# A change to a kernel

A Trainium2 kernel in Tile. Each change is traced through the code before it is run; then its result is given, and at the end why.

## The inputs

From the reference program:

~~~python
D_MODEL = 1024
BATCH = 1
SEQ = 256
DEPTH = 2
GRID_W = 64
CTX_LEN = 256
EPS = 1e-6
NEG_INF = -1e30
POOL_GROUPS = 4
POOL_GROUP_DIM = 128
POOL_DIM = POOL_GROUPS * POOL_GROUP_DIM
POOL_WINDOWS = (2, 4, 8, 16)
HEAD_DIM = 64
N_HEADS = 8
N_KV_HEADS = 2
GQA_GROUP = N_HEADS // N_KV_HEADS
Q_DIM = N_HEADS * HEAD_DIM
KV_DIM = N_KV_HEADS * HEAD_DIM
AB_IN_DIM = POOL_DIM + Q_DIM + 2 * KV_DIM
AB_OUT_DIM = POOL_DIM + Q_DIM
WINDOW = 128
BLOCK = 128
ROPE_THETA = 10000.0
GDN_HEADS = 8
GDN_HEAD_DIM = 128
GDN_DIM = GDN_HEADS * GDN_HEAD_DIM
CONV_K = 5
CHUNK = 64
GDN_IN_DIM = 4 * GDN_DIM + 4 * GDN_HEADS
D_FF = 2816
N_EXPERTS = 8
TOP_K = 2
D_EXPERT = 3584
kernel_name = 'hybrid_pool_swa_gdn_moe_dit'
_drawn_inputs = setup_inputs
def setup_inputs(seed: int = 0) -> dict:
    key = jax.random.key(seed)
    ks = jax.random.split(key, 40)
    f32 = jnp.float32
    D = D_MODEL
    def nrm(i, shape, scale):
        return jax.random.normal(ks[i], shape, f32) * scale
    def gain(i, n):
        return 1.0 + 0.05 * jax.random.normal(ks[i], (n,), f32)
    dt = jnp.exp(jax.random.uniform(ks[27], (2, GDN_HEADS), f32, minval=math.log(1e-3), maxval=math.log(1e-1)))
    dt_bias = dt + jnp.log(-jnp.expm1(-dt))
    return {
        'x': nrm(0, (BATCH, SEQ, D), 1.0),
        'c': nrm(1, (BATCH, D), 1.0),
        'ctx': nrm(2, (BATCH, CTX_LEN, D), 1.0),
        'c_ctx': nrm(3, (D,), 1.0),
        'l0_mod_w': nrm(4, (D, 6 * D), 0.5 * D ** -0.5),
        'l0_mod_b': nrm(5, (6 * D,), 0.02),
        'l0_mix_pre': gain(6, D),
        'l0_mix_post': gain(7, D),
        'l0_ffn_pre': gain(8, D),
        'l0_ffn_post': gain(9, D),
        'l0_w_in': nrm(10, (D, AB_IN_DIM), D ** -0.5),
        'l0_pool_w': nrm(11, (POOL_GROUPS, POOL_GROUP_DIM, POOL_GROUP_DIM), POOL_GROUP_DIM ** -0.5),
        'l0_pool_scale': gain(12, POOL_DIM),
        'l0_sinks': nrm(13, (N_HEADS,), 0.5),
        'l0_w_out': nrm(14, (AB_OUT_DIM, D), AB_OUT_DIM ** -0.5),
        'l0_ffn_w1': nrm(15, (D, D_FF), D ** -0.5),
        'l0_ffn_w3': nrm(16, (D, D_FF), D ** -0.5),
        'l0_ffn_w2': nrm(17, (D_FF, D), D_FF ** -0.5),
        'l1_mod_w': nrm(18, (D, 6 * D), 0.5 * D ** -0.5),
        'l1_mod_b': nrm(19, (6 * D,), 0.02),
        'l1_mix_pre': gain(20, D),
        'l1_mix_post': gain(21, D),
        'l1_ffn_pre': gain(22, D),
        'l1_ffn_post': gain(23, D),
        'l1_w_in': nrm(24, (D, GDN_IN_DIM), D ** -0.5),
        'l1_conv_w': nrm(25, (CONV_K, 3 * GDN_DIM), CONV_K ** -0.5),
        'l1_a_log': jnp.log(jax.random.uniform(ks[26], (2, GDN_HEADS), f32, minval=1.0, maxval=16.0)),
        'l1_dt_bias': dt_bias,
        'l1_out_norm': gain(28, GDN_HEAD_DIM),
        'l1_w_out': nrm(29, (GDN_DIM, D), GDN_DIM ** -0.5),
        'l1_router': nrm(30, (D, N_EXPERTS), D ** -0.5),
        'l1_moe_w1': nrm(31, (N_EXPERTS, D, D_EXPERT), D ** -0.5),
        'l1_moe_w3': nrm(32, (N_EXPERTS, D, D_EXPERT), D ** -0.5),
        'l1_moe_w2': nrm(33, (N_EXPERTS, D_EXPERT, D), D_EXPERT ** -0.5),
    }
def setup_inputs(seed=0):
    import zlib
    import numpy as np
    out = dict(_drawn_inputs(seed))
    spreads = {}
    factors = {'l0_sinks': 8.0, 'l1_mix_post': 2.87, 'l1_ffn_post': 4.36, 'l1_out_norm': 2.668}
    for name, (base, spread) in spreads.items():
        noise = np.random.default_rng([zlib.crc32(name.encode()), seed]).standard_normal(out[name].shape)
        drawn = base * np.exp(spread * noise) if base else spread * noise
        out[name] = jnp.asarray(drawn.astype(out[name].dtype))
    for name, factor in factors.items():
        out[name] = (out[name] * factor).astype(out[name].dtype)
    return out
~~~

## The kernel

This version passes the check below. Parts that the changes do not touch are left out, as marked.

~~~python
import math
from contextlib import ExitStack
import numpy as np
import concourse.bass as bass
import concourse.tile as tile
from concourse import mybir
from concourse._compat import with_exitstack
F32 = mybir.dt.float32
F32R = mybir.dt.float32r
I32 = mybir.dt.int32
BF16 = mybir.dt.bfloat16
AF = mybir.ActivationFunctionType
OP = mybir.AluOpType
AX = mybir.AxisListType
P = 128
D = 1024
KD = D // P
SEQ = 256
# ... lines 19 to 23 left out
FE = 3584
NCH = FE // 512
# ... lines 26 to 30 left out
NSM = 4
NLEAD = 3
NW = 28
NU = 10
NR = 6
# ... lines 36 to 47 left out
def _constants():
# ... lines 49 to 65 left out
    cols, at = [], 0
    for name, a in parts.items():
# ... lines 68 to 70 left out
        cols.append(a)
    return np.concatenate(cols, 1)
def _mixer_constants():
# ... lines 74 to 90 left out
    for g, w in enumerate((2, 4, 8, 16)):
        lo = np.clip(t - w // 2, 0, SEQ)
        hi = np.clip(t + w // 2, 0, SEQ)
        rc[g] = np.float32(1.0) / (hi - lo).astype(np.float32)
# ... lines 95 to 99 left out
def _layout(i):
# ... lines 101 to 127 left out
    for h0 in range(0, NH, 2):
        for c in (1, 2, 0, 3):
            for h in (h0, h0 + 1):
                at = c * NH * HD + h * HD
                blocks.append(w[:, at:at + HD].reshape(KD, P, HD).transpose(1, 0, 2))
                if c < 3:
                    taps.append(a["l1_conv_w"][:, at:at + HD].T)
# ... lines 135 to 141 left out
    for n in ("w1", "w3"):
        w_ = a["l1_moe_" + n].reshape(NE, 2, 4, P, NCH, 512).transpose(0, 4, 1, 3, 2, 5)
        o["moe" + n[1]] = w_.reshape(NE, NCH, 2, P, 2048)
    o["moe2"] = a["l1_moe_w2"].reshape(NE, NCH, 2, 2, P, D).transpose(0, 1, 2, 4, 3, 5).reshape(NE, NCH, 2, P, 2048)
    o["w_out1"] = a["l1_w_out"].reshape(4, 2, P, D).transpose(0, 2, 1, 3).reshape(4, P, 2048)
    return {k: np.ascontiguousarray(v) for k, v in o.items()}
class Ctx:
    pass
@with_exitstack
def trunk(ctx, tc, I, out, dbg=None, stop=None):
    nc = tc.nc
    dbg = dbg or {}
    V, S, G, TE = nc.vector, nc.scalar, nc.gpsimd, nc.tensor
    PSUM = bass.MemoryType.PSUM
    cp = ctx.enter_context(tc.tile_pool(name="cp", bufs=1))
    rawp = ctx.enter_context(tc.tile_pool(name="rawp", bufs=3))
    wp = ctx.enter_context(tc.tile_pool(name="wp", bufs=3))
# ... lines 159 to 165 left out
    def f(ap):
        return ap.bitcast(F32)
# ... lines 168 to 175 left out
        at, n = _CONST_COLS[name]
# ... lines 177 to 194 left out
        modc[l] = modc_
    colm = {}
    for l in ("l0", "l1"):
        colm_ = cp.tile([P, 6, KD, 2], F32, name=f"colm_{l}")
        colm[l] = colm_
    def load(src, pool=None):
        t = (pool or rawp).tile([P, 2048], F32, tag="raw", name="raw")
# ... lines 202 to 209 stand in the diff
    def mm3w(ps, ah, al, bh, bl, start, stop):
        TE.matmul(ps, ah, bh, start=start, stop=False)
        TE.matmul(ps, al, bh, start=False, stop=False)
        TE.matmul(ps, ah, bl, start=False, stop=stop)
    def mm3(ps, ah, al, bh, bl, start, stop):
        TE.matmul(ps, ah, bh, start=start, stop=False)
        TE.matmul(ps, ah, bl, start=False, stop=False)
        TE.matmul(ps, al, bh, start=False, stop=stop)
# ... lines 218 to 226 left out
        S.activation(r, ss, AF.Ln, bias=eps, scale=scale)
        S.activation(r, r, AF.Exp, scale=-0.5)
        return r
    def prenorm_row(x_, w2):
        ss = sp.tile([P, 2], F32, tag="ss2", name="ss2")
        xn = []
        for i in range(2):
            xn_ = w2()
            S.activation(xn_, x_[:, i * 512:(i + 1) * 512], AF.Square, accum_out=ss[:, i:i + 1])
            xn.append(xn_)
# ... lines 237 to 242 left out
    def to_hT(xns, r, ab, ps_of, name):
        A, B = ab
        both_ = hp.tile([P, KD, 2, SEQ], F32R, tag="hx", name=name + "x")
        hi, lo = both_[:, :, 0], both_[:, :, 1]
        hid[name, r] = hi, lo
        wide[name, r] = both_.rearrange("p k i t -> p k (i t)")
        for k2 in range(KD // 2):
            ps = ps_of()
            hf = w2()
            for j in range(2):
# ... lines 253 to 256 left out
                c = slice(j * SEQ, (j + 1) * SEQ)
                S.activation(hf[:, c], ps[:, c], AF.Identity, bias=B[:, k, r:r + 1], scale=A[:, k, r:r + 1])
            hs = hi[:, 2 * k2:2 * k2 + 2, :]
            hf = hf.rearrange("p (k t) -> p k t", k=2)
            S.activation(hs, hf, AF.Copy)
            V.tensor_sub(lo[:, 2 * k2:2 * k2 + 2, :], hf, f(hs))
# ... lines 263 to 265 left out
    def post_begin(ps, grow, ss, w2, junk_of=None):
        junk = (junk_of or w2)()
        S.activation(junk, ps, AF.Square, accum_out=ss)
# ... lines 269 to 271 left out
    def post_end(x_, tmps, ss):
# ... lines 273 to 275 left out
        for i, tmp in enumerate(tmps):
            xs = x_[:, i * 512:(i + 1) * 512]
            V.scalar_tensor_tensor(xs, tmp, r, xs, op0=OP.mult, op1=OP.add)
    def post_residual(x_, halves, grow, w2):
        ss = sp.tile([P, 2], F32, tag="ss2", name="ss2")
        tmps = [post_begin(ps, grow[i], ss[:, i:i + 1], w2) for i, ps in enumerate(halves)]
        post_end(x_, tmps, ss)
    xt = []
    for t in range(2):
        x_ = cp.tile([P, D], F32, name=f"x{t}")
        xt.append(x_)
    hp = ctx.enter_context(tc.tile_pool(name="hp", bufs=2))
# ... lines 288 to 292 left out
    S.activation(ce, cT, AF.Exp, scale=-1.0)
    V.tensor_scalar(ce, ce, 1.0, None, op0=OP.add)
# ... lines 295 to 297 left out
    for i in range(1):
        bt_ = cw.tile([P, 512], F32, name=f"bt{i}")
        G.memset(bt_, 0.0)
        bts.append(bt_)
    glast = cp.tile([P, D], F32, name="glast")
    def hT_tiles(n=T):
        hi, lo = [], []
        for i in range(2):
            both_ = hp.tile([P, 2, KD // 2, n], F32R, tag="hx", name="hh")
            hi.append(both_[:, 0])
            lo.append(both_[:, 1])
        return ([hi[k // 4][:, k % 4, :] for k in range(KD)], [lo[k // 4][:, k % 4, :] for k in range(KD)])
    WAIT = object()
    def flow(*lanes, lead=False):
        lanes = [[g_, rate, 0.0] for g_, rate in lanes]
        head = lanes[0]
        while lanes and not (lead and head not in lanes):
            moved = False
            for lane in list(lanes):
                lane[2] += lane[1]() if callable(lane[1]) else lane[1]
                while lane[2] >= 1:
                    r = next(lane[0], None)
# ... lines 320 to 331 left out
    gq = gqs.enter_context(tc.tile_pool(name="gq", bufs=2))
    l0 = ExitStack()
    xc = l0.enter_context(tc.tile_pool(name="xc", bufs=1))
    for t in range(2, 4):
        x_ = xc.tile([P, D], F32, name=f"x{t}")
        xt.append(x_)
    sinkb = xc.tile([P, 8], F32, name="sinkb")
    pools = xc.tile([P, 4], F32, name="pools")
    for t in range(4):
        src = I["x"] if t < 2 else I["ctx"]
        nc.sync.dma_start(xt[t], src[(t % 2) * P:(t % 2 + 1) * P, :])
# ... lines 343 to 351 left out
    def mod_load(l, j, load=load):
        return [load(I[l + "_mod"][j, s]) for s in range(2)]
    def mod_begin(l, j, load=load, raws=None):
        vec = j // 2
        raws = raws or mod_load(l, j, load)
        ps = psB()
        for k in range(KD):
            g = k % 4
            TE.matmul(ps[32 * g:32 * g + 32, :], cs[:, k, :], raws[k // 4][:, g * 512:(g + 1) * 512],
# ... lines 361 to 369 left out
    def mod_end(begun_):
        l, j, pt = begun_
        vec, half = j // 2, j % 2
        if vec in (2, 5):
            post = w2()
            src = I[l + "_post"][vec // 3:vec // 3 + 1, half * 512:(half + 1) * 512]
            nc.gpsimd.dma_start(post, src.to_broadcast([P, 512]))
            for r in range(2 if l == "l0" else 1):
                key = (l, vec, r)
                dst = glast[:, half * 512:(half + 1) * 512] if key == ("l1", 5, 0) else w2()
                rows.setdefault(key, []).append(dst)
# ... lines 381 to 383 left out
        else:
# ... lines 385 to 391 left out
            if vec in (1, 4):
# ... lines 393 to 395 left out
                ks = slice(half * 4, (half + 1) * 4)
                pre_b = pre[l][:, vec // 3, ks, None].to_broadcast([P, 4, 2])
                V.scalar_tensor_tensor(AB[l, vec // 3][0][:, ks], colm[l][:, vec, ks], 1.0, pre_b,
                                       op0=OP.add, op1=OP.mult)
    def mod_chunk(l, j, load=load, raws=None):
        mod_end(mod_begin(l, j, load, raws))
    begun = []
    def mod_next(l, j, load=load):
        begun.append(mod_begin(l, j, load))
        if len(begun) > 1:
            mod_end(begun.pop(0))
    def mod_rest():
        while begun:
            mod_end(begun.pop(0))
    rawx = l0.enter_context(tc.tile_pool(name="rawx", bufs=NX))
    turn0 = [0]
    def slab0(src):
        turn0[0] += 1
        return load(src, rawp if turn0[0] % (NX + 3) < 3 else rawx)
    hh, hl = hT_tiles()
    xnf = {}
    with ExitStack() as mx:
# ... lines 418 to 420 left out
        for k in range(KD):
            ps = psA()
            for t, xn in enumerate(xns):
# ... lines 424 to 426 left out
            xT.append(xT_)
# ... lines 428 to 462 left out
        def pool_mix(g, ps):
# ... lines 464 to 468 left out
            lo, hi, w = 0, 272, 1
            for s in range(g + 1):
                nx = mp.tile([P, 2, 272], F32, tag="us", name="us", bufs=2)
                if s == 0:
                    V.tensor_add(nx[:, :, 1:272], cur[:, :, 0:271], cur[:, :, 1:272])
                    lo = 1
                else:
                    h = w // 2
                    V.tensor_add(nx[:, :, lo + h:hi - h], cur[:, :, lo:hi - 2 * h], cur[:, :, lo + 2 * h:hi])
                    lo, hi = lo + h, hi - h
# ... lines 479 to 481 left out
            dT.append(dt_)
# ... lines 483 to 490 left out
        def block(ps, w, k0, k1):
            for k in range(k0, k1):
                c = slice(k * P, (k + 1) * P)
                mm3(ps, w[0][:, c], w[1][:, c], hh[k][:, :], hl[k][:, :], k == 0, k == KD - 1)
        def project():
            w = [split_w(raw_in[:, b * 1024:(b + 1) * 1024]) for b in range(2)]
# ... lines 497 to 500 left out
            kT.append(rope(ps[0]))
# ... lines 502 to 508 left out
            vrow.append(vr)
            yield True
            for s in (2, 3, 0, 1):
                raw = slab0(I["w_in"][s])
                if s == 3:
                    nc.sync.dma_start(poolw, I["pool_w"])
                for b in range(2):
                    w = split_w(raw[:, b * 1024:(b + 1) * 1024])
# ... lines 517 to 520 left out
                    else:
                        qT.append(rope(ps))
# ... lines 523 to 532 left out
                TE.matmul(ps, poolw[:, g, :], dT[g], start=True, stop=True)
                S.activation(ch[g][:, :], ps, AF.Copy, scale=pools[:, g:g + 1])
                V.scalar_tensor_tensor(cl[g][:, :], ps, pools[:, g:g + 1], f(ch[g][:, :]),
                                       op0=OP.mult, op1=OP.subtract)
                yield True
        def softmax(qt, kv):
            lat = qt < 2
            k0 = 0 if lat else SEQ
# ... lines 541 to 550 stand in the diff
            l4 = sp.tile([P, 4], F32, tag="l4", name="l4")
            mx_ = sp.tile([P, 4, 2], F32, tag="mx", name="mx")
            for g in range(4):
                h = 4 * kv + g
                n1 = nm[:, g:g + 1]
                ps = psA()
                TE.matmul(ps[:, :nk], qT[g][r64, qt * P:(qt + 1) * P], kT[0][r64, k0:], start=True, stop=True)
# ... lines 558 to 564 left out
                S.activation(prs[g][:, :nk], ps[:, :nk], AF.Exp, bias=n1, scale=0.125, accum_out=l4[:, g:g + 1])
# ... lines 566 to 571 left out
            for g in range(4):
                if g % 2:
                    S.activation(prs[g][:, :nk], prs[g][:, :nk], AF.Copy, scale=l4[:, g:g + 1])
                else:
                    V.tensor_scalar(prs[g][:, :nk], prs[g][:, :nk], l4[:, g:g + 1], None, op0=OP.mult)
            probs[qt, kv] = prs
            yield True
        probs = {}
        def read(qt):
# ... lines 581 to 584 left out
            for kt in range(nt):
                pT = []
                for kv in range(2):
# ... lines 588 to 595 left out
                    pT.append(pT_)
# ... lines 597 to 601 left out
            for g in range(4):
                c = slice(g * P, (g + 1) * P)
                q = slice(qt * P, (qt + 1) * P)
# ... lines 605 to 616 left out
        def soon(cond, gen):
            while not cond():
                yield WAIT
            yield from gen
        def chain(*gens):
            for g_ in gens:
                yield from g_
# ... lines 624 to 637 left out
        for n in range(2):
            for t in order:
                ys[t, n] = psA() if n == 0 else psB()
            for s in range(2):
                raw = slab0(I["w_out"][n, s])
                w = [split_w(raw[:, q * 1024:(q + 1) * 1024]) for q in range(2)]
                if n == 1 and s == 1:
                    early.append(mod_load("l0", 10, slab0))
                def product(t, q, kk):
                    k = 4 * s + 2 * q + kk
                    c = slice(kk * 512, (kk + 1) * 512)
                    tt = slice(t * P, (t + 1) * P)
                    mm3w(ys[t, n], ch[k][:, tt], cl[k][:, tt], w[q][0][:, c], w[q][1][:, c], k == 0, k == KD - 1)
                if s == 0:
                    for q in range(2):
                        for kk in range(2):
                            for t in order:
                                product(t, q, kk)
                else:
                    for t in order:
                        for q in range(2):
                            for kk in range(2):
                                product(t, q, kk)
# ... lines 661 to 670 left out
    by_pow.append(True)
    def ffn(half, acc_of, up_of, load, fill=lambda s: None):
        hi, hilo = hid["f", half][0], wide["f", half]
        acc = {}
        def up(s):
            g_ = w2()
            for b in range(2):
                raw = load(I["ffn13"][2 * s + b])
                hs = w2()
                for i in range(2):
                    ps2 = up_of()
                    wh, wl = split_w(raw[:, i * 1024:(i + 1) * 1024])
                    for k in range(KD):
                        c = slice(k * P, (k + 1) * P)
                        if k < KD - 1:
                            TE.matmul(ps2, wh[:, c], hilo[:, k], start=k == 0, stop=False)
                        TE.matmul(ps2[:, 0:SEQ], wl[:, c], hi[:, k], start=False, stop=False)
                        if k == KD - 1:
                            TE.matmul(ps2, wh[:, c], hilo[:, k], start=False, stop=True)
                    h_ = hs[:, i * SEQ:(i + 1) * SEQ]
                    S.activation(h_, ps2[:, SEQ:], AF.Copy)
                    V.tensor_add(h_, h_, ps2[:, 0:SEQ])
                ps = hs
                gs = g_[:, b * SEQ:(b + 1) * SEQ]
                sg = w2()[:, :SEQ]
                if half:
                    S.activation(sg, ps[:, :SEQ], AF.Silu)
                else:
                    S.activation(sg, ps[:, :SEQ], AF.Tanh, scale=0.5)
                    V.scalar_tensor_tensor(sg, sg, 1.0, ps[:, :SEQ], op0=OP.add, op1=OP.mult)
                V.tensor_mul(gs, sg, ps[:, SEQ:])
                yield True
            gh = gq.tile([P, 512], F32R, tag="gh", name="gh")
            gl = gq.tile([P, 512], F32R, tag="gl", name="gl")
            if half:
                S.activation(gh, g_, AF.Copy)
                V.tensor_sub(gl, g_, f(gh))
            else:
                S.activation(gh, g_, AF.Copy, scale=0.5)
                V.scalar_tensor_tensor(gl, g_, 0.5, f(gh), op0=OP.mult, op1=OP.subtract)
            parts.append((gh, gl))
        def down(s):
            raw = load(I["ffn2"][s])
            gh, gl = parts.pop(0)
            if not acc:
                for t in range(2):
                    for n in range(2):
                        acc[t, n] = acc_of()
            for q in range(2):
                fb = 2 * s + q
                wh, wl = split_w(raw[:, q * 1024:(q + 1) * 1024])
                for t in range(2):
                    for n in range(2):
                        tt = slice(q * SEQ + t * P, q * SEQ + (t + 1) * P)
                        c = slice(n * 512, (n + 1) * 512)
                        mm3w(acc[t, n], gh[:, tt], gl[:, tt], wh[:, c], wl[:, c], fb == 0, fb == FFB - 1)
            yield True
        parts = []
        for s in range(FFB // 2):
            yield from up(s)
            if s:
                yield from down(s - 1)
            fill(s)
        yield from down(FFB // 2 - 1)
        accs[half] = acc
    accs = {}
    def fill(s):
# ... lines 738 to 740 left out
        if s == 1:
            for _ in to_hT([xnf[0], xnf[1]], 0, AB["l0", 1], psB, "f"):
                pass
        if mods:
            mod_next(*mods.pop(0), slab0)
# ... lines 746 to 748 left out
    for _ in to_hT([xnf[2], xnf[3]], 1, AB["l0", 1], psB, "f"):
        pass
    begun.append(mod_begin("l0", 10, raws=early.pop()))
    post_end(xt[1], [tmps[1, 0], tmps[1, 1]], sss[1])
    def stream_hT(half, ps_of):
# ... lines 754 to 757 left out
        for t in range(2):
            xns.append(prenorm_row(xt[2 * half + t], w2))
            yield True
        yield from to_hT(xns, half, AB["l1", 0], ps_of, "j")
        ready_hT.append(half)
    ready_hT = []
    def until(cond):
        while not cond():
            yield WAIT
    def both(*gens):
        gens = list(gens)
        while gens:
            for g_ in list(gens):
                if next(g_, None) is None:
                    gens.remove(g_)
            yield True
    def after(*gens):
        for g_ in gens:
            yield from g_
    flow((ffn(1, psA, psB, slab0, fill), 1))
    down = ffn(0, psB, psA, load)
    flow((stream_hT(1, psA), 1), (down, R0), lead=True)
# ... lines 780 to 782 left out
    up = l1.enter_context(tc.tile_pool(name="up", bufs=NU, reuse_waits="tile", side="right"))
# ... lines 784 to 788 left out
    def u2():
        return up.tile([P, 512], F32, tag="u2", name="u2")
# ... lines 791 to 801 left out
    V.tensor_scalar(onorm, onorm, 0.5, None, op0=OP.mult)
# ... lines 803 to 805 left out
    raw = rawp.tile([P, 2048], F32, tag="raw", name="raw")
# ... lines 807 to 815 left out
    def col(i):
        return slice(i * P, (i + 1) * P)
    def decays(half):
        jh, jl = hid["j", half]
        ps = psA()
# ... lines 821 to 826 left out
        ps = psA()
# ... lines 828 to 840 left out
        S.activation(sgn, sgn, AF.Exp, scale=-1.0)
        S.activation(sgn, sgn, AF.Ln, bias=1.0)
# ... lines 843 to 849 left out
        ps = psA()
# ... lines 851 to 869 left out
    def blocks(p_, c, half, ps_of):
        jh, jl = hid["j", half]
        raw = load(I["w_qkvz"][p_, c])
        ps = ps_of()
        for h in range(2):
            wh, wl = split_w(raw[:, h * 1024:(h + 1) * 1024])
# ... lines 876 to 880 left out
        for ps in blocks(p_, c, half, ps_of):
# ... lines 882 to 894 left out
        S.activation(th, o, AF.Tanh, scale=0.5)
        V.scalar_tensor_tensor(o, th, 1.0, o, op0=OP.add, op1=OP.mult)
        ps = ps_of()
# ... lines 898 to 909 left out
        ps = ps_of()
# ... lines 911 to 915 left out
        active, at = [], 0
# ... lines 917 to 973 left out
        ps = psA()
# ... lines 975 to 980 left out
    def scores(u):
        g = decay[u.half]
        h0 = 2 * u.p
        u.P, u.QK = [], []
        for t in range(2):
# ... lines 986 to 994 left out
            def masked(dst, op):
                for d in range(2):
                    sg = 1 - 2 * d
# ... lines 998 to 1008 left out
            kk = psA()
# ... lines 1010 to 1013 left out
    def read_scores(u):
        for t in range(2):
            kk = psA()
# ... lines 1017 to 1021 left out
    def eliminate(us):
# ... lines 1023 to 1034 left out
        Y = w2()
# ... lines 1036 to 1054 left out
    def inverse(u, t):
        Pt = u.P[t].rearrange("p (s i) -> p s i", s=4)
        Ye = u2()
        for d in range(2):
            src = u.Y[t][d]
            src = (src[:, :, ::-1] if d == 0 else src)[:, :, None, :].to_broadcast([P, 2, 8, 16])
# ... lines 1061 to 1065 left out
        ps = psA()
# ... lines 1067 to 1071 left out
        ps = mm_heads(lambda i: Po[:, col(i)], lambda i: X[:, col(i)])
# ... lines 1073 to 1081 left out
        ps = psA()
        for i in range(4):
            TE.transpose(ps[:, col(i)], H[:, col(i)], ident)
        a, b = slice(0, 64), slice(64, 128)
# ... lines 1086 to 1090 left out
        ps = psA()
# ... lines 1092 to 1098 left out
        ps = psA()
# ... lines 1100 to 1107 left out
    def scan(u):
# ... lines 1109 to 1115 left out
        for step in range(2):
# ... lines 1117 to 1120 left out
            else:
                ps = mm_heads(lambda i: u.kT[:, ht(*tile_(i))], lambda i: st[:, col(i)])
                r = u2()
                for i in range(4):
                    h, t = tile_(i)
                    V.scalar_tensor_tensor(r[:, col(i)], ps[:, col(i)], g.neg_eg[:, i // 2, t, h0 + h:h0 + h + 1],
                                           u.vr[:, ht(h, t)], op0=OP.mult, op1=OP.add)
                rv = lambda i: r[:, col(i)]
                yield True
            ps = mm_heads(lambda i: Ti[tile_(i)[1]][:, col(i)], rv)
            last = lat and step == 1
            if not last:
                vs = u2()
                for d in range(2):
                    s = slice(256 * d, 256 * d + 256)
# ... lines 1136 to 1138 left out
            if lat:
                y = u2()
                S.activation(y, ps, AF.Copy)
                ps4 = mm_heads(lambda i: u.qT[:, ht(*tile_(i))], lambda i: st[:, col(i)])
                yield True
                ps5 = mm_heads(lambda i: u.QK[tt[i // 2]][:, col(i)], lambda i: y[:, col(i)])
                for d in range(2):
                    ot = u.o[:, 256 * tt[d]:256 * tt[d] + 256]
                    src = ps5[:, 256 * d:256 * d + 256]
                    if step == 0:
                        S.activation(ot, src, AF.Copy)
                    else:
                        V.tensor_add(ot, ot, src)
                    for h in range(2):
                        V.scalar_tensor_tensor(ot[:, col(h)], ps4[:, col(2 * d + h)], g.eg[:, d, tt[d], h0 + h:h0 + h + 1],
                                               ot[:, col(h)], op0=OP.mult, op1=OP.add)
            if not last:
                if step == 0:
                    ps = psA()
                    for i in range(4):
                        TE.transpose(ps[:, col(i)], u.kT[:, col(i)], ident)
                    kr = u2()
                    S.activation(kr, ps, AF.Copy)
                ps3 = mm_heads(lambda i: kr[:, ht(*tile_(i))], lambda i: vs[:, col(i)])
# ... lines 1163 to 1165 left out
                else:
                    for i in range(4):
                        h, t = tile_(i)
                        V.scalar_tensor_tensor(sn[:, col(i)], st[:, col(i)], g.cd[:, i // 2, t, h0 + h:h0 + h + 1],
                                               ps3[:, col(i)], op0=OP.mult, op1=OP.add)
# ... lines 1171 to 1174 left out
    def gated(u):
# ... lines 1176 to 1181 left out
        if not yhl:
            both_ = hp.tile([P, 2, KD, SEQ], F32R, tag="hx", name="yh")
            yhl.extend(both_[:, i] for i in range(2))
        yh, yl = yhl
        yield True
        on = u2()
        ps = psA()
        for t in range(2):
            for h in range(2):
                i = 2 * t + h
                S.activation(on[:, col(i)], u.o[:, col(i)], AF.Copy, scale=ss[:, i:i + 1])
                TE.transpose(ps[:, ht(h, t)], on[:, col(i)], ident)
        y = u2()
        V.scalar_tensor_tensor(y, ps, onorm, u.gate, op0=OP.mult, op1=OP.mult)
        hs = yh[:, 2 * u.p:2 * u.p + 2, :].rearrange("p k t -> p (k t)")
        S.activation(hs, y, AF.Copy)
        V.tensor_sub(yl[:, 2 * u.p:2 * u.p + 2, :].rearrange("p k t -> p (k t)"), y, f(hs))
# ... lines 1199 to 1229 left out
    def quad(i, half):
        us = []
        for p_ in (2 * i, 2 * i + 1):
# ... lines 1233 to 1237 left out
            us.append(u)
# ... lines 1239 to 1245 left out
    def pipe(gens):
        yield from staggered(gens, LAG)
        ended.append(True)
# ... lines 1249 to 1257 left out
    r1[0].home = dict(k=g2("gh"), P=g2("gl"), QK=x2)
    r1[1].home = dict(k=g2("gh"), P=x2, QK=x2 if NP > 5 else w2)
# ... lines 1260 to 1266 left out
        at = 2 * "kvqg".index(part[0])
# ... lines 1268 to 1270 left out
    def turned_logits(ps, src, first, last):
        tr = psA()
        for j in range(4):
            TE.transpose(tr[:, col(j)], src[:, col(j)], ident)
# ... lines 1275 to 1277 left out
        for j in range(4):
            TE.matmul(ps[:, 0:NE], T_[:, col(j)], rgain[:, (0 if first else 4) + j, :], start=first and j == 0,
                      stop=last and j == 3)
    def old_logits():
        V.tensor_mul(rgain, router, A1[:, :, 0:1].to_broadcast([P, KD, NE]))
        ps = psA()
# ... lines 1284 to 1287 left out
        for t in range(2):
            ps = psB()
            for n in range(2):
                for _ in turned_logits(ps, xt[t][:, n * 512:(n + 1) * 512], n == 0, n == 1):
                    pass
                yield True
            V.tensor_copy(lgold[:, t], ps[:, 0:NE])
    def output():
# ... lines 1296 to 1301 left out
        for s in range(4):
            yield from until(lambda: (r0 + r1)[s].step >= 5)
            raw = load(I["w_out1"][s])
            w = [split_w(raw[:, q * 1024:(q + 1) * 1024]) for q in range(2)]
            def product(t, n, q):
                k = 2 * s + q
                c = slice(n * 512, (n + 1) * 512)
                mm3w(acc[t, n], yhl[0][:, k, col(t)], yhl[1][:, k, col(t)], w[q][0][:, c], w[q][1][:, c],
# ... lines 1310 to 1322 left out
    flow((after(front(q0, lambda: True), back(q0), back(q1), back(r0), back(r1)), lambda: (RC, RC2)[0 in decay]),
# ... lines 1324 to 1326 left out
         (after(down, stream_hT(0, psB), decays(0)), RD),
# ... lines 1328 to 1332 left out
        return
    rw2 = ctx.enter_context(tc.tile_pool(name="rw2", bufs=NR, reuse_waits="tile", side="right"))
    turn = [0]
    spare = {}
    def slab(src):
        turn[0] += 1
        if turn[0] in spare:
# ... lines 1340 to 1351 stand in the diff
    raws0 = [slab(I[n][0, 0, 0]) for n in ("moe1", "moe3")]
    ready = [split_w(raws0[0][:, 0:1024])]
    grow = rows["l1", 2, 0]
    y = [Ctx(), Ctx()]
    def gained(t, n):
        S.activation(y[t].junk[n], acc[t, n], AF.Square, accum_out=y[t].ss[:, n:n + 1])
        V.tensor_mul(y[t].tmp[n], acc[t, n], grow[n])
# ... lines 1359 to 1364 left out
        V.scalar_tensor_tensor(xs, y[t].tmp[n], y[t].r2, xs, op0=OP.mult, op1=OP.add)
# ... lines 1366 to 1379 left out
    for n in range(2):
        next(a.turned[n])
    next(a.turned[0], None)
# ... lines 1383 to 1387 left out
    ready.append(split_w(raws0[1][:, 0:1024]))
    next(b.turned[0])
    next(a.turned[1], None)
    next(b.turned[1])
    squares(0)
    for n in range(2):
        next(b.turned[n], None)
# ... lines 1395 to 1399 left out
    mo = ctx.enter_context(tc.tile_pool(name="mo", bufs=1, reuse_waits="tile"))
    tm = ctx.enter_context(tc.tile_pool(name="tm", bufs=4, reuse_waits="tile"))
    def m2():
        return tm.tile([P, 512], F32, tag="m2", name="m2")
    lg = mo.tile([P, 2, NE], F32, name="lg")
    yacc = []
    xnh = mo.tile([P, 2, D], F32R, name="xnh")
    xnl = mo.tile([P, 2, D], F32R, name="xnl")
    def normed(t):
        for n in range(2):
            s = slice(n * 512, (n + 1) * 512)
            xn = m2()
# ... lines 1412 to 1414 left out
    def lows(t, n):
        s = slice(n * 512, (n + 1) * 512)
# ... lines 1417 to 1422 left out
    rank = mo.tile([P, 2, NE], F32, name="rank")
    picked = mo.tile([P, 2, NE], BF16, name="picked")
    def ranks(t):
        hf = mo.tile([P, SEQ], F32, tag="hf", name="hf", bufs=2)
        more, same = (hf[:, i * NE * NE:(i + 1) * NE * NE].rearrange("p (e j) -> p e j", e=NE) for i in range(2))
        other = lg[:, t, None, :].to_broadcast([P, NE, NE])
        mine = lg[:, t, :, None].to_broadcast([P, NE, NE])
        V.tensor_tensor(same, other, mine, op=OP.is_equal)
        V.tensor_tensor(more, other, mine, op=OP.is_gt)
# ... lines 1432 to 1445 left out
    ps = psB()
# ... lines 1447 to 1451 left out
    pos = mo.tile([P, 2, NE], F32, name="pos")
    V.scalar_tensor_tensor(pos, picked, -4096.0, ps[:, 0:2 * NE].rearrange("p (t e) -> p t e", t=2),
                           op0=OP.mult, op1=OP.add)
    most = mo.tile([P, 1], F32, name="most")
    dump("pos", pos)
    iota = C("iota")
    comb = mo.tile([P, 2, NE], F32, name="comb")
    most_i = mo.tile([P, 1], I32, name="most_i")
    totals = ps
    def gains():
        ohs = []
        for r in range(2):
            oh_ = mo.tile([P, 2, NE], F32, name=f"oh{r}")
            V.tensor_scalar(oh_, rank, float(r), None, op0=OP.is_equal)
            ohs.append(oh_)
        v0 = mo.tile([P, 2], F32, name="v0")
        V.tensor_reduce(v0, lg, axis=AX.X, op=OP.max)
        V.tensor_mul(lg, lg, ohs[1])
        e2 = mo.tile([P, 2], F32, name="e2")
        V.tensor_reduce(e2, lg, axis=AX.X, op=OP.add)
        V.tensor_sub(e2, e2, v0)
        S.activation(e2, e2, AF.Exp)
        g1 = mo.tile([P, 2], F32, name="g1")
        V.tensor_scalar(g1, e2, 1.0, None, op0=OP.add)
# ... lines 1476 to 1482 left out
    perm = mo.tile([P, nq, nq], F32, name="perm")
    over = mo.tile([P, NE], F32, name="over")
    index = mo.tile([P, nq], I32, name="index")
    pos_s = mo.tile([P, 2, nq], F32, name="pos_s")
    comb_s = mo.tile([P, 2, nq], F32, name="comb_s")
    fold = mo.tile([P, SMALL], F32, name="fold")
    def square(tile_):
        return tile_[:, :nq * nq].rearrange("p (a b) -> p a b", a=nq)
    def sort():
        key = mo.tile([P, SEQ], F32, tag="hf", name="hf", bufs=2)
        tmp = mo.tile([P, SEQ], F32, tag="hf", name="hf", bufs=2)
# ... lines 1494 to 1498 left out
        V.tensor_reduce(ranks_, square(tmp), axis=AX.X, op=OP.add)
# ... lines 1500 to 1504 left out
        for src, dst in ((pos, pos_s), (comb, comb_s)):
            for t in range(2):
                V.tensor_mul(square(tmp), perm, src[:, t, None, 1:NE].to_broadcast([P, nq, nq]))
# ... lines 1508 to 1514 left out
    def gathered(k, rhs, n, dst):
        ps = psA()
# ... lines 1517 to 1520 left out
        hf = mo.tile([P, SEQ], F32, tag="hf", name="hf", bufs=2)
        S.activation(hf[:, :n], ps[:, :n], AF.Identity, bias=B1[:, k, 0:1], scale=A1[:, k, 0:1])
        hi, lo = dst
        src = hf[:, :n] if n == P else hf[:, :n].rearrange("p (e s) -> p e s", e=NSM)
        S.activation(hi, src, AF.Copy)
        V.tensor_sub(lo, src, f(hi))
    def route_large(into, place):
        oh = mo.tile([P, 2, P], F32R, tag="oh", name="oh")
# ... lines 1529 to 1531 left out
        for k in range(KD):
            gathered(k, [oh[:, t, None, :].to_broadcast([P, 2, P]) for t in range(2)], P,
                     (into.x[:, k, 0, :], into.x[:, k, 1, :]))
            if k % 2:
                yield
        ps = psA()
        for t in range(2):
            TE.transpose(ps[:, col(t)], f(oh[:, t]), ident)
        oT = mo.tile([P, 2, P], F32R, tag="oT", name="oT", bufs=2)
        S.activation(oT.rearrange("p t s -> p (t s)"), ps[:, :SEQ], AF.Copy)
        into.oT = lambda t: oT[:, t]
    def route_small(x):
        oh = mo.tile([P, 2, NSM, 2, SMALL], F32R, name="ohs")
# ... lines 1545 to 1547 left out
                                pos_s[:, t, e:e + 1], op0=OP.add, op1=OP.is_equal)
        yield
        for k in range(KD):
            gathered(k, [oh[:, t, :, 0, :] for t in range(2)], SEQ, (x[:, k, :, 0:SMALL], x[:, k, :, SMALL:]))
            if k % 2:
                yield
        for h in range(2):
            ps = psA()
# ... lines 1556 to 1595 stand in the diff
            if small_:
                for i in range(2):
                    for b in range(4):
                        at = (4 * i + b) * SMALL
                        TE.matmul(ps[:, at:at + SMALL], sg[i][:, col(b)], fold, start=True, stop=True)
                g = m2()
                S.activation(g[:, 0:256], ps[:, 0:256], AF.Silu)
                V.tensor_mul(g[:, 256:], g[:, 0:256], ps[:, 256:])
                g4 = g[:, 256:].rearrange("p (b s) -> p b s", b=4)
                gv = gh.rearrange("p (b i s) -> p b i s", b=4, i=2)
                S.activation(gv[:, :, 0, :], g4, AF.Copy)
                V.tensor_sub(gv[:, :, 1, :], g4, f(gv[:, :, 0, :]))
                return gh, None
            for b in range(4):
                TE.transpose(ps[:, col(b)], sg[:, col(b)], ident)
            gl = mo.tile([P, 512], F32R, tag="gl", name="gl")
            S.activation(gh, ps, AF.Copy)
            V.tensor_sub(gl, ps, f(gh))
            return gh, gl
        def down(c, ghl, between=None):
            gh, gl = ghl
            if not y:
                y.extend([psB(), psB()])
# ... lines 1619 to 1638 stand in the diff
            if not yacc:
                yacc_ = mo.tile([P, 2, D], F32, tag="hh", name="yacc")
                yacc.extend(yacc_[:, t] for t in range(2))
            for n in range(2):
                s = slice(n * 512, (n + 1) * 512)
                S.activation(yh_[:, s], y[n], AF.Copy)
                V.tensor_sub(yl_[:, s], y[n], f(yh_[:, s]))
            yield
            for t in range(2):
                for n in range(2):
                    s = slice(n * 512, (n + 1) * 512)
                    ps = psA()
                    TE.matmul(ps, into.oT(t), yh_[:, s], start=True, stop=False)
                    TE.matmul(ps, into.oT(t), yl_[:, s], start=False, stop=True)
                    if first:
                        V.tensor_scalar(yacc[t][:, s], ps, gain(t), None, op0=OP.mult)
                    else:
                        V.scalar_tensor_tensor(yacc[t][:, s], ps, gain(t), yacc[t][:, s], op0=OP.mult, op1=OP.add)
        into.up, into.turn, into.down, into.finish = up, turn_, down, finish
        return into
    xl_ = hp.tile([P, 2, KD, 2, P], F32R, tag="hx", name="xl")
    large = [Ctx() for _ in range(NE - NSM)]
    for i, into in enumerate(large):
        into.small, into.x = False, xl_[:, i % 2]
    ahead = route_large(large[0], lambda t: pos[:, t, 0:1])
    next(ahead)
# ... lines 1665 to 1669 left out
    oTs = mo.tile([P, NSM, 2, P], F32R, name="oTs")
    xs_ = hp.tile([P, KD, NSM, P], F32R, tag="hx", name="xs")
    def sorted_experts():
        for at in range(nq):
            number = nc.values_load(index[0:1, at:at + 1], engines=[mybir.EngineType.SP], min_val=1, max_val=NE - 1)
            def w(n, c, s, number=number):
                return I[n][bass.ds(number, 1), c, s].rearrange("o p f -> (o p) f")
            if at < NSM:
                into = Ctx()
                into.small = True
                into.x = lambda k, at=at: xs_[:, k, at, :]
                into.oT = lambda t, at=at: oTs[:, at, t]
                small.append(into)
            else:
                into = large[at - NSM + 1]
            expert(w, into, lambda t, at=at: comb_s[:, t, at:at + 1])
    def units():
        for c in range(NLEAD):
            yield large[0], c
        ls = [(i, c) for i in range(NE - NSM) for c in range(NCH)][NLEAD:]
        for i in range(NSM):
            for c in range(NCH):
                yield small[i], c
                if ls:
                    j, c_ = ls.pop(0)
                    yield large[j], c_
# ... lines 1696 to 1704 stand in the diff
            sort()
            aheads = [route_small(xs_)]
# ... lines 1707 to 1722 stand in the diff
            i = large.index(into) + 1
            aheads.append(route_large(large[i], lambda t, i=i: pos_s[:, t, NSM + i - 1:NSM + i]))
        for _ in range(3 if n < 3 else 1):
            if n and aheads:
# ... lines 1727 to 1734 stand in the diff
    with tc.If(n_most > CAP):
        with tc.For_i(0, NE) as e:
            one = mo.tile([P, 2, 2], F32, name="one")
            for t in range(2):
                V.scalar_tensor_tensor(one[:, t, 0:1], pos[:, t, bass.ds(e, 1)], -float(CAP), over[:, bass.ds(e, 1)],
                                       op0=OP.add, op1=OP.add)
            V.tensor_copy(one[:, :, 1:2], comb[:, :, bass.ds(e, 1)])
            into = Ctx()
            into.small = False
            x_ = hp.tile([P, 2, KD, 2, P], F32R, tag="hx", name="xl")
            into.x = x_[:, 0]
            for _ in route_large(into, lambda t: one[:, t, 0:1]):
                pass
# ... lines 1748 to 1754 stand in the diff
    halves = [(t, n, slice(n * 512, (n + 1) * 512)) for t in range(2) for n in range(2)]
    tmps = [post_begin(yacc[t][:, s], rows["l1", 5, 0][n], sss[t][:, n:n + 1], m2, psA) for t, n, s in halves]
    rs = [rstd_of_two(ss) for ss in sss]
    for (t, n, s), tmp in zip(halves, tmps):
        V.scalar_tensor_tensor(xt[t][:, s], tmp, rs[t], xt[t][:, s], op0=OP.mult, op1=OP.add)
        nc.sync.dma_start(out[0, t * P:(t + 1) * P, s], xt[t][:, s])
def kernel(**inputs):
# ... lines 1762 to 1774 left out
~~~

## The check

Each version is built for the chip and then run in the instruction-level simulator with its race detector on. The run must end, and the outputs must be finite and agree with the reference within bounds. A version can fail by a data race, a semaphore race, a deadlock, NaN or inf, wrong values, a read of memory that it has not written, or a refusal by the build. The simulator fills memory that was never written with NaN and refuses most reads of bytes that still belong to an earlier tile. Tile gives a tile its slot at its first write; tiles of one tag take their slots in the order in which the code first writes them, while other ready work may be reordered; a deadlock over slots is found when the kernel is built. The race detector takes semaphore waits and drains, with what follows from them, as order. Queue order serves between TensorE's matmuls and transposes, except in the row-tile case below; on another engine it does not order a compute instruction's write after an earlier compute instruction's read, whatever the distance. It also counts as data races, when nothing orders them, two engines on one PSUM bank and 32-partition quadrant, reads included; two matmuls from different row tiles of one tiling mode into one bank and quadrant; and two Pool instructions in which different Q7 cores both read or both write the same 16 partitions, the cores being counted from each operand's start partition. A wait on an engine's compute instruction covers its earlier compute instructions. Most reads of SBUF or PSUM bytes last written under another tensor's name are refused, padding included.

## Change 1, to the kernel above

~~~diff
--- before.py
+++ after.py
@@ -202,8 +202,8 @@
         nc.sync.dma_start(t, src)
         return t
     def split_w(src, n=1024):
-        hi = wp.tile([P, n], F32R, tag="whi", name="whi")
-        lo = wp.tile([P, n], F32R, tag="wlo", name="wlo")
+        both_ = wp.tile([P, 2, n], F32R, tag="w", name="w")
+        hi, lo = both_[:, 0], both_[:, 1]
         S.activation(hi, src, AF.Copy)
         V.tensor_sub(lo, src, f(hi))
         return hi, lo
@@ -541,10 +541,8 @@
             nk = T - k0
             r64 = slice(64 * kv, 64 * kv + 64)
             if kv == 0:
-                prs = []
-                for tag in ("whi", "wlo"):
-                    pr = wp.tile([P, 1024], F32, tag=tag, name="pr")
-                    prs += [pr[:, 0:512], pr[:, 512:1024]]
+                pr = wp.tile([P, 4, 512], F32, tag="w", name="pr")
+                prs = [pr[:, g] for g in range(4)]
             else:
                 prs = [w2() for g in range(4)]
             nm = sp.tile([P, 4], F32, tag="nm", name="nm")
@@ -1340,12 +1338,17 @@
             t = spare[turn[0]]()
             nc.sync.dma_start(t, src)
             return t
-        n = turn[0] - 1 - sum(j < turn[0] for j in spare)
-        return load(src, rawp if n % (NR + 3) < 3 else rw2)
+        return load(src, rw2)
+    def split_slab(src):
+        hi = rawp.tile([P, 2048], F32R, tag="raw", name="whi")
+        lo = wp.tile([P, 2048], F32R, tag="w", name="wlo")
+        S.activation(hi, src, AF.Copy)
+        V.tensor_sub(lo, src, f(hi))
+        return hi, lo
     raw2 = hp.tile([P, 2, 2048], F32, tag="hx", name="raw")
     for j, tag in enumerate(("hh", "hl")):
         spare[1 + j] = lambda j=j: raw2[:, j]
-        spare[NR + 6 + j] = lambda tag=tag: mo.tile([P, 2048], F32, tag=tag, name="raw")
+        spare[NR + 3 + j] = lambda tag=tag: mo.tile([P, 2048], F32, tag=tag, name="raw")
     region = ExitStack()
     region.enter_context(tc.manual_schedule(engines={mybir.EngineType.DVE, mybir.EngineType.Activation,
                                                      mybir.EngineType.PE}))
@@ -1556,40 +1559,58 @@
             for i in range(4):
                 TE.transpose(ps[:, col(i)], f(oh[:, i % 2, 2 * h + i // 2].rearrange("p a s -> p (a s)")), ident)
             S.activation(oTs[:, 2 * h:2 * h + 2].rearrange("p e t s -> p (e t s)"), ps, AF.Copy)
+    pending = []
+    def later(*work):
+        for g_ in pending[:]:
+            g_()
+        pending[:] = work
     def expert(w, into, gain, first=False):
         y = []
         small_ = into.small
         def up(c, ahead=None, raws=None, between=None):
             h1, h3 = psA(), psA()
+            def high(ps, wh, k, s):
+                if small_:
+                    TE.matmul(ps, into.x(k), wh[:, s], start=k == 0, stop=False)
+                else:
+                    TE.matmul(ps, into.x[:, k, 0, :], wh[:, s], start=k == 0, stop=False)
+                    TE.matmul(ps, into.x[:, k, 1, :], wh[:, s], start=False, stop=False)
+            def low(ps, wl, k, s):
+                TE.matmul(ps, into.x(k) if small_ else into.x[:, k, 0, :], wl[:, s], start=False, stop=k == KD - 1)
             for kh in range(2):
                 if kh and between:
                     between()
-                raw1, raw3 = raws or [slab(w(n, c, kh)) for n in ("moe1", "moe3")]
-                raws = None
-                for q in range(2):
-                    if ahead:
+                if raws and not kh:
+                    for q in range(2):
                         next(ahead, None)
-                    for raw_, ps in ((raw1, h1), (raw3, h3)):
-                        wh, wl = ready.pop(0) if ready else split_w(raw_[:, q * 1024:(q + 1) * 1024])
-                        ks = [(4 * kh + 2 * q + kk, slice(kk * 512, (kk + 1) * 512)) for kk in range(2)]
-                        if small_:
-                            for k, s in ks:
-                                TE.matmul(ps, into.x(k), wh[:, s], start=k == 0, stop=False)
-                            for k, s in ks:
-                                TE.matmul(ps, into.x(k), wl[:, s], start=False, stop=k == KD - 1)
-                        else:
-                            for k, s in ks:
-                                mm3w(ps, into.x[:, k, 0, :], into.x[:, k, 1, :], wh[:, s], wl[:, s], k == 0,
-                                     k == KD - 1)
-            if small_:
-                hs = [m2(), m2()]
-                S.activation(hs[0], h1, AF.Copy)
-                S.activation(hs[1], h3, AF.Copy)
-                return hs
-            sg = m2()
-            S.activation(sg, h1, AF.Silu)
-            V.tensor_mul(sg, sg, h3)
-            return sg
+                        for raw_, ps in zip(raws, (h1, h3)):
+                            wh, wl = ready.pop(0) if ready else split_w(raw_[:, q * 1024:(q + 1) * 1024])
+                            for kk in range(2):
+                                s = slice(kk * 512, (kk + 1) * 512)
+                                high(ps, wh, 2 * q + kk, s)
+                                low(ps, wl, 2 * q + kk, s)
+                    next(ahead, None)
+                    next(ahead, None)
+                    continue
+                for name, ps in (("moe1", h1), ("moe3", h3)):
+                    wh, wl = split_slab(slab(w(name, c, kh)))
+                    ks = [(4 * kh + i, slice(i * 512, (i + 1) * 512)) for i in range(4)]
+                    for k, s in ks:
+                        high(ps, wh, k, s)
+                    def lows_(ps=ps, wl=wl, ks=ks):
+                        for k, s in ks:
+                            low(ps, wl, k, s)
+                    later(lows_)
+            def hidden():
+                if small_:
+                    into.sg = [m2(), m2()]
+                    S.activation(into.sg[0], h1, AF.Copy)
+                    S.activation(into.sg[1], h3, AF.Copy)
+                else:
+                    into.sg = m2()
+                    S.activation(into.sg, h1, AF.Silu)
+                    V.tensor_mul(into.sg, into.sg, h3)
+            pending.append(hidden)
         def turn_(sg):
             ps = psA()
             gh = mo.tile([P, 512], F32R, tag="gh", name="gh")
@@ -1619,20 +1640,17 @@
             for fh_ in range(2):
                 if fh_ and between:
                     between()
-                raw_ = slab(w("moe2", c, fh_))
-                for q in range(2):
-                    b = 2 * fh_ + q
-                    wh, wl = split_w(raw_[:, q * 1024:(q + 1) * 1024])
-                    start, stop = c == 0 and b == 0, c == NCH - 1 and b == 3
-                    halves = [slice(n * 512, (n + 1) * 512) for n in range(2)]
-                    if small_:
-                        for n, s in enumerate(halves):
-                            TE.matmul(y[n], gh[:, col(b)], wh[:, s], start=start, stop=False)
-                        for n, s in enumerate(halves):
-                            TE.matmul(y[n], gh[:, col(b)], wl[:, s], start=False, stop=stop)
-                    else:
-                        for n, s in enumerate(halves):
-                            mm3w(y[n], gh[:, col(b)], gl[:, col(b)], wh[:, s], wl[:, s], start, stop)
+                wh, wl = split_slab(slab(w("moe2", c, fh_)))
+                parts_ = [(2 * fh_ + q, n, slice(q * 1024 + n * 512, q * 1024 + (n + 1) * 512))
+                          for q in range(2) for n in range(2)]
+                for b, n, s in parts_:
+                    TE.matmul(y[n], gh[:, col(b)], wh[:, s], start=c == 0 and b == 0, stop=False)
+                    if not small_:
+                        TE.matmul(y[n], gl[:, col(b)], wh[:, s], start=False, stop=False)
+                def lows_(wl=wl, parts_=parts_):
+                    for b, n, s in parts_:
+                        TE.matmul(y[n], gh[:, col(b)], wl[:, s], start=False, stop=c == NCH - 1 and b == 3)
+                later(lows_)
         def finish():
             yhl_ = mo.tile([P, 2, D], F32R, tag="hl", name="yhl_")
             yh_, yl_ = yhl_[:, 0], yhl_[:, 1]
@@ -1696,9 +1714,13 @@
     last = None
     ending, aheads = [], []
     count = NE * NCH
+    def begin_end(into):
+        ending.append(into.finish())
+        next(ending[0])
     for n, (into, c) in enumerate(units()):
         if n == 0:
-            sg = into.up(c, ahead, raws0)
+            into.up(c, ahead, raws0)
+            later()
             for _ in ahead:
                 pass
             gains()
@@ -1707,16 +1729,15 @@
             next(aheads[0])
         else:
             got = []
-            sg = into.up(c, between=lambda: got.append(last.turn(last.sg)))
+            into.up(c, between=lambda: got.append(last.turn(last.sg)))
             if ending:
                 next(ending.pop(), None)
             if n == count - 1:
-                last.down(last.c, got.pop(), lambda: got.append(into.turn(sg)))
+                last.down(last.c, got.pop(), lambda: got.append(into.turn(into.sg)))
             else:
                 last.down(last.c, got[0])
             if last.c == NCH - 1:
-                ending.append(last.finish())
-                next(ending[0])
+                pending.append(lambda last=last: begin_end(last))
         if n == 1:
             sorted_experts()
         if into in large and c == 0 and into is not large[-1]:
@@ -1727,8 +1748,12 @@
                 if next(aheads[0], 0) == 0:
                     aheads.pop(0)
         last = into
-        last.sg, last.c = sg, c
+        last.c = c
     last.down(last.c, got[0])
+    later()
+    while ending:
+        for _ in ending.pop():
+            pass
     for _ in last.finish():
         pass
     n_most = nc.values_load(most_i[0:1, 0:1], min_val=0, max_val=SEQ + CAP - SMALL)
@@ -1748,7 +1773,10 @@
             expert(lambda n, c, s: I[n][bass.ds(e, 1), c, s].rearrange("o p f -> (o p) f"), into,
                    lambda t: one[:, t, 1:2])
             for c in range(NCH):
-                into.down(c, into.turn(into.up(c)))
+                into.up(c)
+                later()
+                into.down(c, into.turn(into.sg))
+                later()
             for _ in into.finish():
                 pass
     sss = [sp.tile([P, 2], F32, tag="ss2", name="ss2") for t in range(2)]
~~~

### Trace

**Step 1. The hunks.**
- `split_w`: `whi` and `wlo` become one tile `w`, [P, 2, n], in `wp`.
- `softmax`: `pr` becomes one [P, 4, 512] tile of tag `w`.
- `slab`: always loads into `rw2`. The second spare pair moves from turns 12, 13 to 9, 10. `split_slab` puts hi in `rawp` tag `raw` and lo in `wp` tag `w`.
- `later` and `pending` are new. `up` defers its low matmuls and `hidden`, and the result goes to `into.sg`.
- `down` defers its low matmuls.
- Main loop: `begin_end` is deferred, the last iteration reads `into.sg`, and flushes follow the loop.
- `If` branch: flushes around `down`.

**Step 2. Space in `wp` and `rawp`.** Before, 3 × 4096 for `whi` plus 3 × 4096 for `wlo` gave 24576 bytes per partition. Now `w` is 2 × 1024 × 4 = 8192 bytes, times 3 = 24576. `pr` is 4 × 512 × 4 = 8192, and lo is 2048 × 4 = 8192. Hi is 8192 in an 8192-byte `raw` slot. Nothing grows.

**Step 3. Do split views keep their bytes?** `hi, lo = both_[:, 0], both_[:, 1]` are each [P, n] and each fully written. `prs[g]` is `pr[:, g]`, written and read over `:nk`. Each view is written under its own tile before it is read.

**Step 4. Spare turns.** Turns 1, 2 are `raws0`. At n = 0, kh = 1 takes turns 3, 4. At n = 1, `up` takes 5 to 8, which with 3, 4 fills the NR = 6 slots of `rw2`; `down` takes 9, 10, which are `hh` and `hl` of `mo`. `yacc` and `yhl_` come much later, in `finish`. Any earlier holder of those tags is in left-out lines.

**Step 5. n = 0.** `ready` holds two pairs, for `raws0[0]` and `raws0[1]`, q = 0, popped in that order by `zip(raws, (h1, h3))`. k = 2q + kk covers 0 to 3, with `start` at k = 0. One `next(ahead)` comes before each q and two more before kh = 1, as many as before. Each x[:, k] is therefore made before its use. kh = 1 then covers k = 4 to 7, and the stop falls in the last low at k = 7, issued by `later()` after `up`. `hidden` follows it, so `large[0].sg` exists before n = 1.

**Step 6. A middle trip, n = 1 and 2, same expert.** On entry to n = 2, `pending` is `[lows_]` of the fh = 1 part of the previous `down`. The first `later(lows_)` in `up` runs it. Only at kh = 1 does `between` call `turn(last.sg)`, which writes a new tile of tag `gh`. The old `gh` has had its last reader by then. `into.sg` is overwritten only in the following `down`, when `[lows3, hidden]` runs, so `last.sg` is still the older unit's. Accumulation order in y is high, low, next high, with one start on each bank. This holds.

**Step 7. Slots of `w` and `raw`.** At split number k, low k−1 is pending; low k−3 was issued after high k−2. Three `w` slots suffice. Each hi is read only by the `tensor_sub` of its own `split_slab` and the high matmuls right after it, so three `raw` slots suffice as well.

**Step 8. `finish`.** `begin_end` is appended after the last low of c = 6, so it runs right behind it, and `if ending` completes it in the same iteration. Small k has c = k mod 7 while its large partner has c = (k + 3) mod 7, so two endings never meet. The second half of `finish` takes `psA` tiles while this unit's h1 and h3 are still open. The size of `psA` is in left-out lines; the allocator takes from a free pool.

**Step 9. The last iteration.** The units are 3 + 28 + 25 = 56. The large list ends after 25 pairs, so the last three units are small[3] with c = 4, 5, 6. At n = 55, `into` and `last` are the same object, small[3], and `last.c` = 5. Trace `last.down(last.c, got.pop(), lambda: got.append(into.turn(into.sg)))`:
- fh = 0: highs read gh(5), then `later` runs lows3 and `hidden`. `into.sg` is now c = 6's. Pending: lows(5, 0).
- fh = 1: `between()` runs `turn`, which makes gh(6) by `mo.tile([P, 512], F32R, tag="gh", name="gh")` and writes it. Then highs(5, 1) read gh(5), `later` runs lows(5, 0), and lows(5, 1) stays pending.
- `last.c` was 5, so no `begin_end`; no `later()` follows.
- After the loop, `last.down(last.c, got[0])` with c = 6: highs(6, 0) read gh(6) and write y[0], y[1]. Only then does `later(lows_)` issue lows(5, 1), which read `gh[:, col(b)]` of gh(5) and write the same y[0], y[1].

**Step 10. How many slots does `gh` have?** `mo` is opened with `bufs=1`, and the tile call gives no `bufs`. gh(6) therefore needs gh(5)'s slot, and the slot is released only after all accessors of gh(5).

**Step 11. Could reordering rescue it?** Before the change, the last readers of gh(5) were the fh = 1 products. They come after gh(6)'s write in the code but depend on nothing of gh(6), so they could go ahead of it. Now the last readers are lows(5, 1). Both they and highs(6, 0) accumulate into the y of small[3]: `if not y` created it once, at c = 0. The write-after-write dependency puts lows(5, 1) behind highs(6, 0). The cycle is:
- the write of gh(6) waits for the release of gh(5);
- the release waits for lows(5, 1);
- lows(5, 1) wait for highs(6, 0) on y;
- highs(6, 0) wait for the write of gh(6).

No schedule breaks it, since each edge is a slot or data dependency.

**Step 12. The `If` branch.** There `up`, `later()`, `down(c, turn(...))`, `later()` run in turn. The last lows are flushed before the next `turn`, so that path has no such cycle. The final `later()` before `last.finish()` also completes y.

**Step 13. Weighing.** Space, split views, spares, the `ahead` count and the middle trips close. The last unit does not: one `gh` slot is asked for again while a deferred reader of its old contents is queued behind a reader of the new contents on the same accumulator. A slot cycle is found when the kernel is built, ahead of any simulated value. The forecast is a deadlock at the build; the remaining doubt is in unseen lines.

Verdict before the run: it deadlocks (chance of passing: 10 in 100).

### Result

The version deadlocked.

~~~text
DeadlockException: Deadlock detected!
Tile gh_17142 (needed by I-17154, InstActivation from kernel.py::1627) is waiting for a slot of tag 'gh' (without tag= or offset=, a tile's tag is its name) of pool 'mo' (bufs=1); all of that tag's slots are held by gh_17081.
If the tiles on a line above must be live at the same time, raise bufs= for their tag or give some of them another tag.
  line 1799, in kernel: with tile.TileContext(nc) as tc:
~~~

## Trying a fix

Steps 9 to 11 found it: gh_17142 is unit 6's gh, I-17154 its Copy in turn_, and gh_17081 is unit 5's gh in the only slot of tag `gh` in mo. The last turn must follow the flush of lows(5, 1), which precedes every product of unit 6.

~~~diff
--- before.py
+++ after.py
@@ -1734,5 +1734,7 @@
                 next(ending.pop(), None)
             if n == count - 1:
-                last.down(last.c, got.pop(), lambda: got.append(into.turn(into.sg)))
+                last.down(last.c, got.pop())
+                later()
+                got.append(into.turn(into.sg))
             else:
                 last.down(last.c, got[0])
~~~

The down of unit 5 runs hidden in its first half, so into.sg exists; later() then issues lows(5, 1), the last reader of the old gh, before the new one is written. y keeps its accumulation order, and got[0] is the new result. No tile is added. The remaining risk is a second fault behind this one: values, PSUM pressure around the deferred finish, or the earlier spare turns, which rest partly on left-out lines. Chance of passing: 77 in 100.

The patched version passed the check.

The run, on the simulator and not on a chip, confirms that issuing the last turn behind the flush removes the deadlock and that no second fault stood behind it. The patch cures the fault and keeps the change. It gives up the turn between the two halves of the c = 5 `down`, and leaves that function's `between` unused. "which precedes every product of unit 6" is too wide: the flush precedes the products of the c = 6 `down`, while those of its `up` come earlier.

## Why change 1 failed

The deciding rule comes from the check's terms and the code: a tile takes its slot at its first write, and with one slot that write waits for every reader of the old tile. Such a reader must not stand, on a shared accumulator, behind an instruction that needs the new tile.

Before the change, the c = 5 low products were issued inside their own `down` and needed nothing from c = 6. In the other trips of the main loop the second `later(lows_)` of `down` is followed by an `up`, whose first flush comes before its `between`.

On a chip. The build stops while the instructions are being ordered, so no program exists and nothing reaches a chip.

The trace in hindsight. The forecast was right, and steps 9 to 11 decided it. Recounted: 3 + 28 + 25 = 56 units, the last at n = 55, with `last.c` = 5; turns 3 to 8 fill the six `rw2` slots, and 9 and 10 are the spares; the split sizes are 8192 bytes.

One sentence of step 6 is false: the order in y is not high, low, next high. Within one `down` the fh = 1 highs are issued before the fh = 0 lows, as step 9 itself traces. The first high still starts each bank and the last low still stops it, so the forecast is untouched. Step 5 is loose: only h3's stop is left to the `later()` after `up`, since h1's last low is issued inside `up` by the second `later(lows_)`.

Step 8 rested on left-out lines and a guess: "the allocator takes from a free pool" does not show how many `psA` slots exist while h1 and h3 wait for `hidden`. Step 4 likewise left the earlier holders of `hh` and `hl` to unseen lines. The patched version keeps `next(ending.pop(), None)` before `down` and keeps the spare turns, and it passed, so neither doubt held a fault that the check finds.

To carry over. When a change defers a tile's last readers into a queue flushed later, check in every trip, above all one where the call order differs, whether the tile that reuses their slot is written before the flush. If it is, ask whether the deferred readers also wait, through a shared accumulator or otherwise, for an instruction that needs the new tile; if they do not, they can still go ahead of its write.
